# A change to a kernel

A Trainium2 kernel in raw Bass. Each change is traced through the code before it is run; then its result is given, and at the end why.

## The inputs

From the reference program:

~~~python
D_MODEL = 1024
BATCH = 1
SEQ = 1024
DEPTH = 2
DEC_BATCH = 8
DEC_SEQ = 8
PAST_LEN = 8192
PAGE_SIZE = 128
N_EVEN = (DEPTH + 1) // 2
N_ODD = DEPTH // 2
HEAD_DIM = 64
SB_HEADS = 8
SB_WIDTH = SB_HEADS * HEAD_DIM
SB_BLOCK = 128
SSM_WIDTH = D_MODEL // 2
SSM_GROUP = 16
SSM_GROUPS = SSM_WIDTH // SSM_GROUP
SSM_STATE = 64
DIL_PATTERNS = ((128, 1), (512, 4), (2048, 16))
DIL_HEADS = 4
DIL_WIDTH = DIL_HEADS * HEAD_DIM
DIL_BLOCK = 128
ML_HEADS = 4
ML_HEAD_DIM = 128
ML_WIDTH = ML_HEADS * ML_HEAD_DIM
ML_CHUNK = 64
D_FF = 4 * D_MODEL
ROPE_THETA = 10000.0
LN_EPS = 1e-5
DN_ALPHA = (2 * DEPTH) ** 0.25
DN_BETA = (8 * DEPTH) ** -0.25
EVEN_IN = 3 * SB_WIDTH + SSM_WIDTH
EVEN_OUT = SB_WIDTH + SSM_WIDTH
ODD_IN = 3 * len(DIL_PATTERNS) * DIL_WIDTH + 4 * ML_WIDTH + 2 * ML_HEADS
ODD_OUT = DIL_WIDTH + ML_WIDTH
kernel_name = "hybrid_sb_s5_dilated_mlstm_step"
~~~

The reference program's inputs, by name, type and shape:

~~~text
x_prompt: float32 [1, 1024, 1024]
x_sample: float32 [8, 8, 1024]
cache_sb_kv: float32 [1, 640, 128, 2, 8, 64]
state_ssm: float32 [1, 8, 2, 32, 64]
cache_dil0_kv: float32 [1, 8, 128, 2, 4, 64]
cache_dil1_kv: float32 [1, 8, 512, 2, 4, 64]
cache_dil2_kv: float32 [1, 8, 2048, 2, 4, 64]
state_mlstm_c: float32 [1, 8, 4, 128, 128]
state_mlstm_n: float32 [1, 8, 4, 128]
state_mlstm_m: float32 [1, 8, 4]
page_table: int32 [8, 64]
w_in_even: float32 [1, 1024, 2048]
w_out_even: float32 [1, 1024, 1024]
sb_bias: float32 [1, 8]
ssm_lambda_re: float32 [1, 32, 64]
ssm_lambda_im: float32 [1, 32, 64]
ssm_log_dt: float32 [1, 32]
ssm_b_re: float32 [1, 32, 64, 16]
ssm_b_im: float32 [1, 32, 64, 16]
ssm_c_re: float32 [1, 32, 16, 64]
ssm_c_im: float32 [1, 32, 16, 64]
ssm_d: float32 [1, 32, 16]
ssm_w_glu: float32 [1, 512, 512]
w_in_odd: float32 [1, 1024, 4360]
w_out_odd: float32 [1, 768, 1024]
mlstm_b_if: float32 [1, 2, 4]
ln_mix_g: float32 [2, 1024]
ln_mix_b: float32 [2, 1024]
ln_ffn_g: float32 [2, 1024]
ln_ffn_b: float32 [2, 1024]
ffn_w1: float32 [2, 1024, 4096]
ffn_w2: float32 [2, 4096, 1024]
~~~

## The kernel

This version passes the check below. Parts that the changes do not touch are left out, as marked.

~~~python
from contextlib import ExitStack
import numpy as np
import concourse.bass as bass
import concourse.mybir as mybir
F32 = mybir.dt.float32
I32 = mybir.dt.int32
F32R = mybir.dt.float32r
ALU = mybir.AluOpType
ACT = mybir.ActivationFunctionType
AX = mybir.AxisListType
P = 128
SEQ = 1024
DB, DS = 8, 8
NSMP = DB * DS
# ... lines 15 to 29 left out
def next_left(nc):
    return (nc._sbuf_addr_for_side("left") + 31) // 32 * 32
class Kernel:
    def __init__(self, nc, io, ctx):
        self.nc, self.io, self.ctx = nc, io, ctx
        self.ident = ctx.enter_context(nc.sbuf_tensor("ident", [P, P], F32))
        self.eps = ctx.enter_context(nc.sbuf_tensor("eps", [P, 1], F32))
        self.sems, self.late = [], []
        self.x = self.xT = None
        self.x_given = [io["x_prompt"][0, t * P:(t + 1) * P, :] for t in range(TT - 1)] + [io["x_sample"].rearrange("b s d -> (b s) d")]
# ... lines 40 to 46 left out
        return self.nc.alloc_sbuf_tensor_at(name, [P, KD, NT], F32R, offset=self.xT_at)
    def sem(self, name):
        self.sems.append(self.nc.alloc_semaphore(name))
        return self.sems[-1]
    def late_sem(self, name, value):
        sem = self.nc.alloc_semaphore(name)
# ... lines 53 to 59 left out
    def __init__(self, raw_at, first, second):
        self.raw_at, self.pieces = raw_at, (first, second)
# ... lines 62 to 65 left out
    def __init__(self, K, name, shape, source, side="right", at=None):
        self.K, self.source, self.ctx = K, source, ExitStack()
        if at is None:
            self.w = self.ctx.enter_context(K.nc.sbuf_tensor(name, shape, F32, side=side))
        else:
            self.w = K.nc.alloc_sbuf_tensor_at(name, shape, F32, offset=at)
        self.ready = K.nc.alloc_semaphore(name + "_ld")
# ... lines 73 to 83 left out
    def __init__(self, eng, sem, base=0):
        self.eng, self.sem, self.n, self.base = eng, sem, 0, base
# ... lines 86 to 93 left out
def turn_and_project(K, T, xH, xL, qT_at, uT_at, I, space):
    nc, io = K.nc, K.io
    w_in = io["w_in_even"][0].rearrange("(k p) n -> p k n", p=P)
    RING, PIECES, NB = 4, 4, 6
    PK = KD // PIECES
    with ExitStack() as ctx:
        sb = lambda name, shape, dt=F32: ctx.enter_context(nc.sbuf_tensor("pe_" + name, shape, dt))
        at = lambda name, offset, dt: nc.alloc_sbuf_tensor_at("pe_" + name, [P, KD, HALF], dt, offset=offset)
# ... lines 102 to 298 left out
    def __init__(self, K, ctx):
        self.K = K
        sb = lambda name, shape, dt=F32: ctx.enter_context(K.nc.sbuf_tensor("si_" + name, shape, dt, side="right"))
        self.table = sb("table", [1, DB * NPAGES], I32)
        self.bias, self.mask = sb("bias", [P, 1]), sb("mask", [P, 2, 4, NSMP])
        self.hmask, self.sel = sb("hmask", [P, 2, P]), sb("sel", [P, 4, 2 * DS])
        self.table_loaded, self.loaded, self.cleared = K.sem("si_tab"), K.sem("si_ld"), K.sem("si_clr")
        self.kv_loaded = [[K.sem(f"si_kv{i}_{b}") for b in range(2)] for i in range(SLOTS)]
        self.cache = K.io["cache_sb_kv"][0].rearrange("n (p r) c h d -> n p r (c h d)", r=2)
        self.kv = []
# ... lines 309 to 315 left out
    def load(self, sp):
        io = self.K.io
        sp.dma_start(self.table[:, :], io["page_table"].rearrange("b n -> (b n)").rearrange("(a n) -> a n", a=1)).then_inc(self.table_loaded, 16)
        for c, b, at, src in row_blocks():
            for hh in range(2):
                p = at + DS * hh
                sp.dma_start(self.bias[p:p + DS, :], io["sb_bias"][0, 2 * c + hh:2 * c + hh + 1].partition_broadcast(DS)).then_inc(self.loaded, 16)
            sp.dma_start(self.mask[at:at + 2 * DS, :, :, :], io["c_smask"][:, src:src + 2 * DS].rearrange("m p a k -> p m a k")).then_inc(self.loaded, 16)
        sp.wait_ge(self.cleared, 2)
        for c, b, at, src in row_blocks():
            sp.dma_start(self.hmask[at:at + 2 * DS, b, :], io["c_hmask"][src:src + 2 * DS, P * c:P * (c + 1)]).then_inc(self.loaded, 16)
            sp.dma_start(self.sel[at:at + 2 * DS, c, :], io["c_sel"][src:src + 2 * DS, :]).then_inc(self.loaded, 16)
        sp.wait_ge(self.table_loaded, 16)
# ... lines 329 to 351 left out
def stick_both(K, T, I, factors):
    nc, io = K.nc, K.io
    blocks = prompt_blocks()
    NB, NU, CH = len(blocks), 2 * len(blocks), PIECE * P
    with ExitStack() as ctx:
        sb = lambda name, shape, dt=F32: ctx.enter_context(nc.sbuf_tensor("ss_" + name, shape, dt))
        newacc = sb("newacc", [P, 4, P])
        places = [next_left(nc)]
# ... lines 360 to 367 left out
        kv, kv_loaded, bias, mask, hmask, sel = I.kv, I.kv_loaded, I.bias, I.mask, I.hmask, I.sel
# ... lines 369 to 385 left out
        to = ctx.enter_context(nc.psum_tensor("ss_to", [P, 512], F32))
        op = to[:, CH:CH + P]
        S = {n: K.sem("ss_" + n) for n in (
            "set", "qbd", "zn", "dve", "wn", "wnt", "wntc", "pvn", "newacc", "k_turned", "logits",
            "share", "kept", "summed", "weights", "w_turned", "wT_ready", "pv_done", "om", "sel", "out", "znc", "nkept", "nsh")}
# ... lines 391 to 400 left out
        first = lambda k: blocks[k][3] == blocks[k][1] + 1
# ... lines 402 to 795 left out
SG, SC, SS = 32, 16, 64
SJ = SG * SS // P
# ... lines 798 to 804 left out
LC = DS
NCH = SEQ // LC
NC = NCH + DB
QUARTER = 4
LAGS = [(0, 3), (3, 3), (6, 2)]
class SpaceInputs:
    def __init__(self, K, ctx):
        self.K = K
        sb = lambda name, shape: ctx.enter_context(K.nc.sbuf_tensor("s5i_" + name, shape, F32, side="right"))
        self.lam, self.ldt, self.ssm_d = sb("lam", [P, 2, SJ]), sb("ldt", [P, SJ]), sb("d", [P, 4])
        self.bn = sb("bn", [P, 2, SJ, SC])
        self.loaded = K.nc.alloc_semaphore("s5i_ld")
    LOADS = 7
    def load(self, sp):
        io, ld = self.K.io, self.loaded
        flat = lambda n: io[n][0].rearrange("g p -> (g p)").rearrange("(j p) -> p j", p=P)
        with self.K.nc.allow_non_contiguous_dma(reason="small"):
            sp.dma_start(self.lam[:, 0, :], flat("ssm_lambda_re"), allow_slow_non_contiguous=True).then_inc(ld, 16)
            sp.dma_start(self.lam[:, 1, :], flat("ssm_lambda_im"), allow_slow_non_contiguous=True).then_inc(ld, 16)
            for half in range(2):
                src = io["ssm_log_dt"][0].rearrange("(j a) -> a j", a=2)[half]
                sp.dma_start(self.ldt[half * SS:(half + 1) * SS, :], src.partition_broadcast(SS), allow_slow_non_contiguous=True).then_inc(ld, 16)
            for r, n in enumerate(("ssm_b_re", "ssm_b_im")):
                sp.dma_start(self.bn[:, r], io[n][0].rearrange("(j a) p c -> (a p) j c", a=2)).then_inc(ld, 16)
            sp.dma_start(self.ssm_d[:, :], io["ssm_d"][0].rearrange("(q g) c -> (g c) q", q=4), allow_slow_non_contiguous=True).then_inc(ld, 16)
class SpaceFactors:
    def __init__(self, K, I, ctx):
        self.K, self.I = K, I
        sb = lambda name, shape: ctx.enter_context(K.nc.sbuf_tensor("s5f_" + name, shape, F32, side="right"))
        self.cf, self.pw = sb("cf", [P, 24, SJ]), sb("pw", [P, 2, LC + 1, SJ])
        self.bb, self.tmpb = sb("bb", [P, 2, SJ, SC]), sb("tmpb", [P, SJ, SC])
        self.m8 = self.cf[:, 3, :]
        self.dt_set, self.lrdt_set, self.mag_set, self.red_set, self.trig_set, self.own = (
            K.sem("s5f_" + n) for n in ("dt", "lrdt", "mag", "red", "trig", "own"))
        self.pad_own, self.pad_zero = K.sem("s5f_pad"), K.sem("s5f_pz")
        self.c_loaded, self.h0_loaded = K.nc.alloc_semaphore("s5f_cld"), K.nc.alloc_semaphore("s5f_h0ld")
# ... lines 841 to 844 left out
    def load(self, sp):
        io = self.K.io
        with self.K.nc.allow_non_contiguous_dma(reason="small"):
            for r, n in enumerate(("ssm_c_re", "ssm_c_im")):
                for dup in range(2):
                    sp.dma_start(self.cn[:, r, :, dup, :], io[n][0].rearrange("(q g) c p -> (g c) q p", q=4)).then_inc(self.c_loaded, 16)
        sp.dma_start(self.h0n[:, :, :], io["state_ssm"][0].rearrange("b r g p -> (b r) (g p)").rearrange("q (j s) -> q j s", j=SJ)).then_inc(self.h0_loaded, 16)
# ... lines 852 to 889 left out
        a.activation(m8, lrdt, ACT.Exp, scale=float(LC)).then_inc(self.mag_set, 1)
# ... lines 891 to 991 left out
    nc, io = K.nc, K.io
# ... lines 993 to 995 left out
        sb = lambda name, shape, dt=F32: ctx.enter_context(nc.sbuf_tensor("s5_" + name, shape, dt))
# ... lines 997 to 1014 left out
        W = LC * SJ * SC
# ... lines 1016 to 1018 left out
        G = [g.rearrange("p (r n) -> p r n", r=2) for g in (work[:, 0, 0:2 * QUARTER * NCH],
                                                            cpad[:, :, :, :].rearrange("p r j c -> p (r j c)"))]
# ... lines 1021 to 1023 left out
        S = {n: K.sem("s5_" + n) for n in ("padz", "kz", "caz", "own",
                                           "cturn", "cS", "hturn", "h0", "wturn", "bT", "kd", "KT", "xd", "xc", "cat", "ca",
                                           "tapped", "rin", "pin", "scan", "pback", "Hset", "Hn", "yd", "yc", "lastr", "fin", "fturn", "osem", "sto")}
# ... lines 1027 to 1168 left out
                    v.sem_inc(S["fin"], 1)
# ... lines 1170 to 1269 left out
    nc, io = K.nc, K.io
# ... lines 1271 to 1273 left out
        sb = lambda name, shape: ctx.enter_context(nc.sbuf_tensor("gp_" + name, shape, F32))
        wg, sq, y = T["wg"], sb("sq", [P, 4, NT]), sb("y", [P, 4, NT])
        banks = [ctx.enter_context(nc.psum_tensor(f"gp_b{i}", [P, 512], F32)) for i in range(8)]
        cubic, sig, gelu, done, gates, fin = (K.sem("gp_" + n) for n in ("cub", "sig", "gelu", "done", "gate", "fin"))
# ... lines 1278 to 1280 left out
        places = lambda x, s: x[:, tokens(s)].rearrange("p (t k) -> p t k", k=NC)
# ... lines 1282 to 1332 left out
def project_and_norm(K, tag, weights, kt, residual, gain, bias, high_part, low, ahead, given=None, high_w=None):
    nc, io = K.nc, K.io
    LAG = 2
    with ExitStack() as ctx:
        sb = lambda name, shape: ctx.enter_context(nc.sbuf_tensor(f"{tag}_{name}", shape, F32))
# ... lines 1338 to 1348 left out
        centred, scaled, normed, turned, high, split = (K.sem(f"{tag}_{n}") for n in ("cen", "scl", "nrm", "trn", "high", "low"))
# ... lines 1350 to 1352 left out
                def load(t):
                    sp.dma_start(K.x[0:rows_of(t), t, :], residual[t]).then_inc(x_loaded[t], 16)
# ... lines 1355 to 1533 left out
def feed_forward(K, tag, layer, xH, xL, first_w1, gain, bias, rows, behind=None):
    nc, io = K.nc, K.io
    w1d = io["ffn_w1"][layer].rearrange("(k p) n -> p k n", p=P)
    w2d = io["ffn_w2"][layer].rearrange("(c f p) n -> c p f n", f=FC // P, p=P)
    UP, DOWN = KF * 3, 2 * TT
    flat = lambda ap: ap.rearrange("p a b -> p (a b)")
    HSLOTS = 3
    with ExitStack() as ctx:
        sb = lambda name, shape, dt=F32: ctx.enter_context(nc.sbuf_tensor(f"{tag}_{name}", shape, dt))
# ... lines 1543 to 1561 left out
        dn_b = [ctx.enter_context(nc.psum_tensor(f"{tag}_d{i}", [P, 512], F32)) for i in range(4)]
# ... lines 1563 to 1590 left out
        first = lambda i, c: isinstance(i, int) and i == 0 and c == 0
# ... lines 1592 to 1913 left out
WINDOWS = ((128, 1), (512, 4), (2048, 16))
DILH = 4
# ... lines 1916 to 1923 left out
    r, at = t * P // (SEQ // step), t * P % (SEQ // step)
# ... lines 1925 to 1927 left out
        self.K, self.G, self.weights, self.ahead = K, G, weights, ahead
# ... lines 1929 to 1931 left out
        first = SEQ - WINDOWS[0][0]
# ... lines 1933 to 1944 left out
        K, G, nc = self.K, self.G, self.K.nc
        at = lambda name, shape, offset, dt=F32: nc.alloc_sbuf_tensor_at("dp_" + name, shape, dt, offset=offset)
# ... lines 1947 to 1965 left out
    def load(self, sp):
        self.weights.start(sp)
        sp.dma_start(self.wv[:, :, :], self.w_in[:, :, 2 * DW:3 * DW]).then_inc(self.v_loaded, 16)
        sp.dma_start(self.rope[:, :, :, :], self.K.io["c_rope"][0]).then_inc(self.rope_ld, 16)
    def sync(self, sp):
        G = self.G
# ... lines 1972 to 2076 left out
        G = self.G
# ... lines 2078 to 2088 left out
    nc, io = K.nc, K.io
# ... lines 2090 to 2095 left out
    before = [tile_tokens(g - 1, t).start >= tile_step(g - 1) for t in range(NTL)]
    with ExitStack() as ctx:
        sb = lambda name, shape: ctx.enter_context(nc.sbuf_tensor(tag + name, shape, F32))
# ... lines 2099 to 2103 left out
        places = G["split"][g]
        wh, wl = fp32r("wh", [P, KD, 2 * DW], places["wh"]), fp32r("wl", [P, KD, 2 * DW], places["wl"])
        xh, xl = ([fp32r(f"{n}{i}", [P, KD, P], places[n][i]) for i in range(2)] for n in ("xh", "xl"))
        z, pT = sb("z", [P, 2, DILH, 2 * P]), sb("pT", [P, DILH, 2 * P])
# ... lines 2108 to 2110 left out
        mask = sb("mask", [P, 2 * P])
# ... lines 2112 to 2116 left out
        ld, qk_done, v_done, products, rotated, v_copied, turned, copied, v_stored, q_kept = (
            K.sem(tag + n) for n in ("ld", "qk", "v", "ab", "rot", "vc", "trn", "cp", "vs", "qkp"))
        mask_ld, logits, z_ready, m_ready, exps, probs, lse_ready, w_turned, pT_ready, out_done, o_copied, l_turned, l_copied, dv, lg = (
            K.sem(tag + n) for n in ("mld", "lgt", "z", "m", "e", "p", "lse", "t", "pT", "o", "oc", "lt", "lc", "dv", "lg"))
# ... lines 2121 to 2337 left out
                def keep_sums(u):
                    a.wait_ge(l_turned, u + 1)
                    a.activation(lseT[:, tile_tokens(g - 1, u)], l_b, ACT.Copy).then_inc(l_copied, 1)
# ... lines 2341 to 2380 left out
def last_prompt_and_rows(K, G, weights, next_weights, first_keys):
# ... lines 2382 to 2384 left out
    NTL, ZN = SEQ // P, 3
# ... lines 2386 to 2389 left out
    with ExitStack() as ctx:
# ... lines 2391 to 2409 left out
        ld, pe_s, dv, ac, st, zeroed = (K.sem("mr_" + n) for n in ("ld", "pe", "dv", "ac", "st", "zero"))
# ... lines 2411 to 2416 left out
        with nc.Block() as block:
# ... lines 2418 to 2510 left out
            def _(v):
# ... lines 2512 to 2524 left out
                def scale(u):
# ... lines 2526 to 2651 left out
def dilated_combine(K, tag, oT, lse, cT, slices, beside=None):
    nc, io = K.nc, K.io
    ntok = cT.shape[2]
    with ExitStack() as ctx:
        sb = lambda name, shape: ctx.enter_context(nc.sbuf_tensor(tag + name, shape, F32))
        mx, sel, t = sb("mx", [DILH, ntok]), sb("sel", [P, 2, P]), sb("t", [P, 512])
        ex, w = [sb(f"e{g}", [DILH, ntok]) for g in range(3)], sb("w", [P, ntok])
        banks = [ctx.enter_context(nc.psum_tensor(f"{tag}b{i}", [P, 512], F32)) for i in range(6)]
        ld, dv, e_, wr, br, us, centred, summed, logs, normed = (
# ... lines 2661 to 2663 left out
        if beside:
            mkT, first_keys, w_keys, w_next = beside
            key_b = [ctx.enter_context(nc.psum_tensor(f"{tag}k{i}", [P, 512], F32)) for i in range(2)]
            keys_done, keys_kept, moved = (K.sem(tag + n) for n in ("kd", "kk", "mv"))
        with nc.Block() as block:
# ... lines 2669 to 2738 left out
            def _(pe):
# ... lines 2740 to 2749 left out
                for i, (pair, n0, nn) in enumerate(units):
                    if i >= 2:
                        pe.wait_ge(us, i - 1)
                    for g in range(3):
                        rows = slice(32 * g, 32 * g + DILH)
# ... lines 2755 to 2759 left out
MH, MD = 4, 128
MW = MH * MD
MC0 = 9 * DW
# ... lines 2763 to 2768 stand in the diff
    mqT, mkT, kn, ve, og = G["mqT"], G["mkT"], G["kn"], G["ve"], G["og"]
    SLABS = [("k", MC0 + MW + MSLAB, 1)]
# ... lines 2771 to 2788 left out
    NB = 4
    groups = range(3)
    NK = P + NSMP
    NKV = 3 * DB
    per_class = [min(WINDOWS[g][1], DS) for g in groups]
    rows = [io[f"cache_dil{g}_kv"][0].rearrange("b (n r) s h d -> b n r s (h d)", r=WINDOWS[g][1]) for g in groups]
# ... lines 2795 to 2798 left out
    with ExitStack() as ctx:
        sb = lambda name, shape: ctx.enter_context(nc.sbuf_tensor("mp_" + name, shape, F32))
        slab = [first_slab.w, sb("w1", [P, KD, MSLAB])]
        w_loaded = [first_slab.ready, K.sem("mp_w1l")]
        banks = [ctx.enter_context(nc.psum_tensor(f"mp_b{i}", [P, 512], F32)) for i in range(NB)]
# ... lines 2804 to 2810 stand in the diff
        s_ = sb("s", [P, 2, DB, DS, DILH])
        mask, z = sb("mask", [NSMP, 3, NK]), sb("z", [NSMP, DILH, NK])
# ... lines 2813 to 2817 left out
        pT = [[pT0[:, 0:4], pT0[:, 4:8]], [pT1[0][:, :, :, :], pT1[1][:, :, :, :]], [pT2[:, 0:4], pT2[:, 4:8]]]
# ... lines 2819 to 2825 left out
        n_b = [s_bank[1 + i][0:NSMP, 0:2 * NSMP].rearrange("p (a k) -> p a k", a=2) for i in range(2)]
# ... lines 2827 to 2830 left out
        q_out, mask_ld, mult, red, pv = (K.sem("mp_" + n) for n in ("qo", "mk", "mu", "red", "pv"))
        k_ld, q_ld = ([K.sem(f"mp_{n}{i}") for i in range(SETS)] for n in ("kl", "ql"))
        v_ld = [K.sem(f"mp_vl{i}") for i in range(2)]
        raw, centred, exps, scaled, logs, lse_set, turned, l_turned, probs, lse_out, new_out, new_kept, fin, dv = (
            K.sem("mp_" + n) for n in ("raw", "cen", "exp", "scl", "log", "lse", "trn", "ltr", "prb", "lo", "no", "nk", "fin", "dv"))
        cleared, rows_ld, zeroed, masked, gathered = (K.sem("mp_" + n) for n in ("clr", "rld", "zero", "msk", "gat"))
# ... lines 2837 to 2844 left out
        with nc.Block() as block:
            @block.sync
            def _(sp):
# ... lines 2848 to 2865 left out
                for j in range(4):
                    at = slice(QUAD * j, QUAD * (j + 1))
                    sp.dma_start(hm[at, :], io["c_hmask"][0:QUAD, 0:DW]).then_inc(rows_ld, 16)
# ... lines 2869 to 2874 stand in the diff
                p.wait_ge(ones, 1)
                for half in range(2):
                    p.memset(pT[1][half].rearrange("p b c r -> p (b c r)"), 0.0).then_inc(zeroed, 1)
                p.wait_ge(zeroed, 2)
                for n in range(NKV):
# ... lines 2880 to 2884 left out
                    k4 = kc[n % SETS][:, 0:c * DW].rearrange("p (c e) -> p c e", c=c).unsqueeze(1).to_broadcast([P, DS // c, c, DW])
# ... lines 2886 to 2891 stand in the diff
                    s, kind, f, n = units[i]
# ... lines 2893 to 2981 left out
            def _(a):
# ... lines 2983 to 2998 left out
                def load(s):
                    col = SLABS[s][1]
                    a.dma_start(slab[s % 2][:, :, :], w_in[:, :, col:col + MSLAB]).then_inc(w_loaded[s % 2], 16)
# ... lines 3002 to 3025 left out
                def keep_sums(g):
                    a.wait_ge(l_turned, g + 1)
                    a.activation(G["lseTs"][g][:, :], l_b, ACT.Copy).then_inc(lse_out, 1)
# ... lines 3029 to 3073 left out
            def _(v):
# ... lines 3075 to 3094 left out
                def scale(g):
# ... lines 3096 to 3132 left out
def mlstm_states(K, G, ahead):
    nc, io = K.nc, K.io
    mqT, mkT, kn, ve, og, Mrow, cols, wold = (G[n] for n in ("mqT", "mkT", "kn", "ve", "og", "Mrow", "cols", "wold"))
    units = [(c, h) for c in range(NCK) for h in range(MH)]
    NU = len(units)
    W, L, RING = MD + 1, TT - 1, 4
# ... lines 3139 to 3141 left out
    def sample_at(s, j):
        h, off = divmod(s - j, PER)
# ... lines 3144 to 3184 stand in the diff
        with nc.Block() as block:
            @block.sync
            def _(sp):
# ... lines 3188 to 3194 stand in the diff
                    sp.dma_start(craw[:, h % 2], io["state_mlstm_c"][0, :, h].rearrange("b v k -> v b k")).then_inc(cl[h % 2], 16)
# ... lines 3196 to 3210 stand in the diff
                sp.wait_ge(dil_kept, 1)
                ahead.start(sp)
                running(4)
                running(5)
# ... lines 3215 to 3224 left out
                sp.wait_ge(s_sto, 1)
                sp.dma_start(io["mlstm_n_sample"][0].rearrange("b h k -> (b h) k"), sns[:, :]).then_inc(sto, 16)
            @block.tensor
            def _(pe):
# ... lines 3229 to 3253 stand in the diff
                        pe.wait_ge(hc, u)
                    pe.transpose(h_b[:, :], hg[:, u % 2, :], K.ident[:, :]).then_inc(ht, 1)
# ... lines 3256 to 3274 left out
                def sample_values(h):
# ... lines 3276 to 3278 left out
                    for b in range(DB):
                        pe.matmul(sv_b[:, 1, :], qm[:, b, :], sCT[:, h % 2, b, :], start=(b == 0), stop=(b == DB - 1))
                    pe.matmul(sv_b[:, 0, :], spT[:, :], ve[0:NSMP, L, h, :], start=True, stop=True).then_inc(s_nd, 1)
                def new_states(h, i):
                    b0, b1 = GROUPS[i]
                    if i == 0:
                        pe.wait_ge(kr, h + 1)
                        if h >= 1:
                            pe.wait_ge(ur, 3 * h)
                    if i == 2:
                        pe.wait_ge(ur, 3 * h + 1)
                    for b in range(b0, b1):
                        mm = pe.matmul(su_b[i % 2][:, b - b0, :], kwm[:, b, :], ve[0:NSMP, L, h, :], start=True, stop=True)
                    mm.then_inc(pd, 1)
                def sample_turn(h):
                    pe.wait_ge(s_hr, h + 1)
                    pe.transpose(sh_b[:, 0:NSMP], shg[:, :], K.ident[0:NSMP, 0:NSMP]).then_inc(s_ht, 1)
                def state_out(h, q):
                    if q == 1:
                        pe.wait_ge(co, 2 * h + 1)
                    else:
                        pe.wait_ge(ur, 3 * h + 3)
                    for b in range(4):
                        mm = pe.transpose(t_b[:, b, :], sCT[:, h % 2, 4 * q + b, 0:MD], K.ident[:, :])
                    mm.then_inc(to, 1)
# ... lines 3304 to 3310 left out
                for s in range(STEPS):
                    if s < NU:
                        scores(s)
                    if 1 <= s <= NU:
                        values(s - 1)
                    if 3 <= s < NU + 3:
                        turn(s - 3)
                    if sample_at(s, 8) is not None:
                        new_states(sample_at(s, 8), 2)
                    if sample_at(s, 0) is not None:
                        sample_scores(sample_at(s, 0))
                    for q in range(2):
                        if sample_at(s, 9 + q) is not None:
                            state_out(sample_at(s, 9 + q), q)
                        if sample_at(s, 3 + q) is not None:
                            state_in(sample_at(s, 3 + q), q)
                    if sample_at(s, 5) is not None:
                        sample_values(sample_at(s, 5))
                    if s == 4:
                        spread_shares()
                    if sample_at(s, 6) is not None:
                        if s == 6:
                            pe.wait_ge(d_us, 2)
                        new_states(sample_at(s, 6), 0)
                        new_states(sample_at(s, 6), 1)
                    if sample_at(s, 7) is not None:
                        sample_turn(sample_at(s, 7))
                pe.wait_ge(cu, NU)
                for h in range(MH):
                    mm = pe.transpose(s_b[:, h, :], CT[:, h, 0:MD], K.ident[:, :])
                mm.then_inc(c_done, 1)
# ... lines 3342 to 3354 stand in the diff
                    for b in range(DB):
                        ins = p.tensor_copy(qm[:, b, b * DS:(b + 1) * DS], mqT[:, h, SEQ + b * DS:SEQ + (b + 1) * DS])
                    ins.then_inc(pre, 1)
                def place_keys(h):
                    if h >= 1:
                        p.wait_ge(pd, 3 * h)
                    p.tensor_tensor(wsm[:, :], bmask[:, :], cols[0:NSMP, L, 3, h:h + 1].to_broadcast([NSMP, DB]), ALU.mult).then_inc(wsr, 1)
                    p.wait_ge(wsr, h + 1)
# ... lines 3363 to 3370 stand in the diff
                for u in range(2, NU):
                    c, h = units[u]
                    if h == 1 and 2 <= c + 1 < NCK:
                        add_mask(c + 1)
# ... lines 3375 to 3384 left out
            def _(v):
# ... lines 3386 to 3400 left out
                def dilated_outputs(pair):
# ... lines 3402 to 3407 left out
                    v.sem_inc(d_us, 1)
                v.memset(CT[:, :, :].rearrange("p a b -> p (a b)"), 0.0).then_inc(c0, 1)
                def weights(u):
                    v.wait_ge(ex, u + 1)
# ... lines 3412 to 3428 stand in the diff
                    step(v.reciprocal(f, d))
                    if u >= 2:
                        v.wait_ge(ht, u - 1)
                    v.scalar_tensor_tensor(hg[:, u % 2, :], n[:, 0:MD], f, og[:, c, h * MD:(h + 1) * MD], ALU.mult, ALU.mult).then_inc(hr, 1)
# ... lines 3433 to 3442 left out
                def sample_outputs(h):
# ... lines 3444 to 3452 left out
                    v.scalar_tensor_tensor(shg[:, :], snm[:, 0:MD], f, og[0:NSMP, L, h * MD:(h + 1) * MD], ALU.mult, ALU.mult).then_inc(s_hr, 1)
                def decay(h):
                    c = sCT[:, h % 2, :, :]
                    step(v.tensor_tensor(c, c, wold[:, h, NCK:NE].unsqueeze(2).to_broadcast([P, DB, W]), ALU.mult))
                def add_states(h, i):
# ... lines 3458 to 3466 stand in the diff
                    if s < NU:
                        weights(s)
# ... lines 3469 to 3475 stand in the diff
                        sample_weights(sample_at(s, 3))
                    if sample_at(s, 6) is not None:
# ... lines 3478 to 3486 left out
                        dilated_outputs(1)
# ... lines 3488 to 3495 stand in the diff
            @block.scalar
            def _(a):
                def state_in(h, q):
# ... lines 3499 to 3503 left out
                    if q == 1:
                        a.activation(sCT[:, h % 2, :, MD:W], nT[:, :, h:h + 1], ACT.Copy).then_inc(cin, 1)
                def sample_exponents(h):
                    a.wait_ge(ms_, h + 1)
                    a.activation(se[:, :], se[:, :], ACT.Exp, bias=cols[0:NSMP, L, 0, h:h + 1], scale=-1.0).then_inc(s_ex, 1)
# ... lines 3509 to 3514 stand in the diff
                    a.wait_ge(to, 2 * h + q + 1)
                    if h == 0 and q == 0:
                        a.wait_ge(d_us, 2)
                    a.activation(scs[:, h % 2, 4 * q:4 * q + 4, :], t_b[:, :, :], ACT.Copy).then_inc(co, 1)
                load_exp_and_ln(nc)
                for s in range(STEPS):
                    if s < NU:
                        c, h = units[s]
# ... lines 3523 to 3529 stand in the diff
                    if s == 0:
                        a.wait_ge(nin, 1)
                        a.activation(nT[:, :, :].rearrange("p b h -> p (b h)"), sh_b[:, 0:DB * MH], ACT.Copy).then_inc(nTr, 1)
                        a.wait_ge(nTr, 1)
                    if sample_at(s, 8) is not None:
# ... lines 3535 to 3540 stand in the diff
                        if sample_at(s, 4 + q) is not None:
                            state_in(sample_at(s, 4 + q), q)
                    if 1 <= s <= NU:
                        u = s - 1
                        c, h = units[u]
# ... lines 3546 to 3552 stand in the diff
                            a.activation(dex[g][:, :], lseTs[g][:, :], ACT.Exp).then_inc(d_e, 1)
                    elif s == 2:
                        a.wait_ge(d_sum, 1)
# ... lines 3556 to 3567 left out
def program(nc, io):
    with ExitStack() as ctx:
        K = Kernel(nc, io, ctx)
        with ExitStack() as even:
# ... lines 3572 to 3602 left out
            with nc.sbuf_tensor("po0_wh1", [P, 4, D], F32R) as second:
# ... lines 3604 to 3631 left out
        G["Mrow"], G["cols"], G["wold"] = (kept.enter_context(nc.sbuf_tensor(n, shape, F32)) for n, shape in (
            ("Mrow", [MH, NT]), ("cols", [P, TT, 4, MH]), ("wold", [P, MH, NE])))
        G["Mrow_kept"] = nc.dram_tensor("Mrow_kept", (MH, SEQ), F32, kind="Internal").ap()
# ... lines 3635 to 3697 left out
class FirstChunk(Ahead):
    def __init__(self, K, layer):
        super().__init__(K, f"w1_{layer}", [P, KD * FC], K.io["ffn_w1"][layer].rearrange("(k p) n -> p k n", p=P)[:, :, 0:FC], side="left")
        self.high_at = next_left(K.nc)
        self.high = self.ctx.enter_context(K.nc.sbuf_tensor(f"w1h_{layer}", [P, KD, FC], F32R, side="left"))
        self.low_at = next_left(K.nc)
        self.low = self.ctx.enter_context(K.nc.sbuf_tensor(f"w1l_{layer}", [P, KD, FC], F32R, side="left"))
        self.high_set, self.low_set, self.early = K.sem(f"w1h_{layer}"), K.sem(f"w1l_{layer}"), K.sem(f"w1e_{layer}")
        self.banks = [self.ctx.enter_context(K.nc.psum_tensor(f"up{layer}_{i}", [P, 512], F32)) for i in range(4)]
        self.next_source = K.io["ffn_w1"][layer].rearrange("(k p) n -> p k n", p=P)[:, :, FC:2 * FC]
# ... lines 3708 to 3801 left out
~~~

## The check

Each version is built for the chip and then run in the instruction-level simulator with its race detector on. The run must end, and the outputs must be finite and agree with the reference within bounds. A version can fail by a data race, a semaphore race, a deadlock, NaN or inf, wrong values, a read of memory that it has not written, or a refusal by the build. The simulator fills memory that was never written with NaN and refuses most reads of bytes that still belong to an earlier tile.

## Change 1, to the kernel above

~~~diff
--- before.py
+++ after.py
@@ -2763,6 +2763,32 @@
 NCK = SEQ // P
 NE = NCK + DB
 MSLAB = 256
+class StateInputs:
+    BYTES = 8192
+    def __init__(self, K, at):
+        nc, self.io, self.at = K.nc, K.io, at
+        places = [("first", [P, MH, P]), ("mask", [P, P]), ("selh", [MH, MH, P]), ("smask", [NSMP, NSMP]),
+                  ("bmask", [NSMP, DB]), ("nraw", [DB * MH, P]), ("dsel", [DILH, 2, P])]
+        tiles = []
+        for name, shape in places:
+            tiles.append(nc.alloc_sbuf_tensor_at("mi_" + name, shape, F32, offset=at))
+            at += (4 * int(np.prod(shape[1:])) + 31) // 32 * 32
+        assert at <= self.at + self.BYTES
+        self.first, self.mask, self.selh, self.smask, self.bmask, self.nraw, self.dsel = tiles
+        self.mask_ld, self.first_ld, self.tables_ld, self.dsel_ld, self.masked = (
+            K.sem("mi_" + n) for n in ("ld", "m0", "tab", "sel", "msk"))
+    def load(self, sp, Mrow_kept):
+        sp.dma_start(self.first[:, :, :], Mrow_kept[:, 0:P].partition_broadcast(P)).then_inc(self.first_ld, 16)
+        sp.dma_start(self.mask[:, :], self.io["c_mlmask"]).then_inc(self.mask_ld, 16)
+        sp.dma_start(self.nraw[:, :], self.io["state_mlstm_n"][0].rearrange("b h k -> (b h) k")).then_inc(self.tables_ld, 16)
+        sp.dma_start(self.selh[:, :, :], self.io["c_selh"]).then_inc(self.tables_ld, 16)
+        sp.dma_start(self.smask[:, :], self.io["c_mlmask_s"]).then_inc(self.tables_ld, 16)
+        sp.dma_start(self.bmask[:, :], self.io["c_bmask"]).then_inc(self.tables_ld, 16)
+        sp.dma_start(self.dsel[:, :, :], self.io["c_selpair"]).then_inc(self.dsel_ld, 16)
+    def add_first(self, p):
+        p.wait_ge(self.first_ld, 16)
+        p.wait_ge(self.mask_ld, 16)
+        p.tensor_tensor(self.first[:, :, :], self.first[:, :, :], self.mask[:, :].unsqueeze(1).to_broadcast([P, MH, P]), ALU.add).then_inc(self.masked, 1)
 def mlstm_project(K, G, first_slab):
     nc, io = K.nc, K.io
     w_in = io["w_in_odd"][0].rearrange("(k p) n -> p k n", p=P)
@@ -2804,7 +2830,9 @@
         s_bank = [ctx.enter_context(nc.psum_tensor(f"mp_s{i}", [P, 512], F32)) for i in range(4)]
         done, copied, ones = K.sem("mp_done"), K.sem("mp_copied"), K.sem("mp_one")
         set_size = 4 * DS * DW
+        kc_at = next_left(nc)
         kc2, vc = sb("kc", [P, 2, DS * DW]), sb("vc", [P, 2, DS * DW])
+        state_inputs = G["state_inputs"] = StateInputs(K, kc_at + set_size)
         kc = [kc2[:, 0, :], kc2[:, 1, :], nc.alloc_sbuf_tensor_at("mp_kc2", [P, DS * DW], F32, offset=G["kn_at"])[:, :]]
         qb = [nc.alloc_sbuf_tensor_at(f"mp_qb{i}", [P, DS * DW], F32, offset=at)[:, :]
               for i, at in enumerate((G["og_at"], G["og_at"] + set_size, G["kn_at"] + set_size))]
@@ -2869,6 +2897,8 @@
                     sp.dma_start(gather[at, DS * j:DS * (j + 1)], io["c_sel"][0:QUAD, 0:DS]).then_inc(rows_ld, 16)
                 for n in range(SETS, NKV):
                     keys(n)
+                sp.wait_ge(mult, NKV)
+                state_inputs.load(sp, G["Mrow_kept"])
             @block.gpsimd
             def _(p):
                 p.memset(ve[:, :, :, MD:MD + 1], 1.0).then_inc(ones, 1)
@@ -2886,6 +2916,7 @@
                     p.tensor_tensor(q4, q4, k4, ALU.mult).then_inc(mult, 1)
                 p.wait_ge(mult, NKV)
                 p.memset(kc[0], 0.0).then_inc(zeroed, 1)
+                state_inputs.add_first(p)
             @block.tensor
             def _(pe):
                 def unit(i):
@@ -3144,41 +3175,50 @@
         return h if off == 0 and 0 <= h < MH else None
     with ExitStack() as ctx:
         sb = lambda name, shape: ctx.enter_context(nc.sbuf_tensor("mc_" + name, shape, F32))
-        CT, mask, Mall = sb("CT", [P, MH, W]), sb("mask", [P, P]), sb("Mall", [P, RING, MH, P])
+        ready = G["state_inputs"]
+        CT, later = sb("CT", [P, MH, W]), sb("Mall", [P, RING - 1, MH, P])
+        Mall = [ready.first[:, :, :]] + [later[:, i] for i in range(RING - 1)]
+        mask = ready.mask
         e, pT, kw, hg = (sb(n, [P, 2, P]) for n in ("e", "pT", "kw", "hg"))
         nm, den = sb("nm", [P, 2, W]), sb("den", [P, 2, 2])
         kept_at = G["rows_at"] + 4 * 2 * DB * P
         cs, ns, sns = (nc.alloc_sbuf_tensor_at(name, shape, F32, offset=kept_at + 4 * at) for name, shape, at in (
             ("mc_cs", [P, MH, P], 0), ("mc_ns", [MH, P], MH * P), ("ms_ns", [DB * MH, P], (MH + 1) * P)))
         rows = lambda name, shape: ctx.enter_context(nc.sbuf_tensor("ms_" + name, shape, F32))
+        qm = rows("qm", [P, DB, NSMP])
+        assert next_left(nc) <= ready.at
+        ctx.enter_context(nc.sbuf_tensor("mc_room", [P, (ready.at + ready.BYTES - next_left(nc)) // 4], F32))
         sCT = rows("CT", [P, 2, DB, W])
         craw = nc.alloc_sbuf_tensor_at("ms_craw", [P, 2, DB, P], F32, offset=K.xT_at + 4 * 6 * NT)
         scs = nc.alloc_sbuf_tensor_at("ms_cs", [P, 2, DB, P], F32, offset=G["rows_at"])
-        nraw, nT, nTo = rows("nraw", [DB * MH, P]), rows("nT", [P, DB, MH]), rows("nTo", [P, DB, MH])
-        selh, smask, bmask = rows("selh", [MH, MH, P]), rows("mask", [NSMP, NSMP]), rows("bmask", [NSMP, DB])
-        qm, kwm, wsm = rows("qm", [P, DB, NSMP]), rows("kwm", [NSMP, DB, P]), rows("wsm", [NSMP, DB])
+        nraw, selh, smask, bmask, dsel = ready.nraw, ready.selh, ready.smask, ready.bmask, ready.dsel
+        nT, nTo = rows("nT", [P, DB, MH]), rows("nTo", [P, DB, MH])
+        kwm, wsm = rows("kwm", [NSMP, DB, P]), rows("wsm", [NSMP, DB])
         se, spT, shg, snm, sden = rows("e", [NSMP, NSMP]), rows("pT", [NSMP, NSMP]), rows("hg", [NSMP, P]), rows("nm", [NSMP, W]), rows("den", [NSMP, 2])
         oTs, lseTs, cTs = G["oTs"], G["lseTs"], G["cT"][:, :, SEQ:NT]
-        dmx, dsel, dt_ = rows("dmx", [DILH, NSMP]), rows("dsel", [DILH, 2, P]), rows("dt", [P, NSMP])
+        dmx, dt_ = rows("dmx", [DILH, NSMP]), rows("dt", [P, NSMP])
         dex, dw = ([rows(f"{n}{g}", [DILH, NSMP]) for g in range(3)] for n in ("de", "dw"))
-        d_ld, d_dv, d_cen, d_e, d_sum, d_log, d_nrm, d_wr, d_br, d_us = (
-            K.sem("dd_" + n) for n in ("ld", "dv", "cen", "e", "sum", "log", "nrm", "wr", "br", "us"))
+        d_ld, s_ld, masked = ready.dsel_ld, ready.tables_ld, ready.masked
+        d_dv, d_cen, d_e, d_sum, d_log, d_nrm, d_wr, d_br, d_us = (
+            K.sem("dd_" + n) for n in ("dv", "cen", "e", "sum", "log", "nrm", "wr", "br", "us"))
         bank = lambda name, shape: ctx.enter_context(nc.psum_tensor(name, shape, F32))
-        s_b, n_b, u_b, h_b = bank("mc_s", [P, MH, P]), bank("mc_n", [P, 2, W]), bank("mc_u", [P, W]), bank("mc_h", [P, P])
+        s_b, n0_b, u0_b, h_b = bank("mc_s", [P, MH, P]), bank("mc_n", [P, 2, W]), bank("mc_u", [P, 3, W]), bank("mc_h", [P, P])
+        n_b = [n0_b[:, :, :], u0_b[:, 1:3, :]]
+        u_b = [u0_b[:, 0, :], s_b[:, 2:4, :].rearrange("p a b -> p (a b)")[:, 0:W]]
         t_b, sn_b = bank("ms_t", [P, 4, P]), bank("ms_sn", [P, 512])
         su_b = [bank(f"ms_u{i}", [P, 3, W]) for i in range(2)]
         ss_b = sn_b[0:NSMP, 0:2 * NSMP].rearrange("p (a k) -> p a k", a=2)
         sv_b = sn_b[0:NSMP, 2 * NSMP:2 * NSMP + 2 * W].rearrange("p (a k) -> p a k", a=2)
         sh_b = sn_b[:, 2 * NSMP + 2 * W:3 * NSMP + 2 * W]
         nTo_b = sn_b[0:DB * MH, 2 * NSMP:2 * NSMP + P]
-        ld, sc, ex, er, pr, nd, hr, ht, hc, kwr, ud, cu, dv, fin, c_done, c0 = (
-            K.sem("mc_" + n) for n in ("ld", "sc", "ex", "er", "pr", "nd", "hr", "ht", "hc", "kw", "ud", "cu", "dv", "fin", "cd", "c0"))
+        sc, ex, er, pr, nd, hr, ht, hc, kwr, ud, cu, dv, fin, c_done, c0 = (
+            K.sem("mc_" + n) for n in ("sc", "ex", "er", "pr", "nd", "hr", "ht", "hc", "kw", "ud", "cu", "dv", "fin", "cd", "c0"))
         sto = K.late_sem("mc_sto", 48)
-        n_scaled, masked, dil_kept, m_ld = K.sem("mc_nsc"), K.sem("mc_masked"), K.sem("mc_dk"), [K.sem(f"mc_m{c}") for c in range(RING)]
-        s_ld, tin, cin, s_sc, ms_, s_ex, s_pr, s_nd, ur, s_hr, s_ht, s_hc, pre, to, co, s_sto, nin, kr, pd = (
-            K.sem("ms_" + n) for n in ("ld", "tin", "cin", "sc", "ms", "ex", "pr", "nd", "ur", "hr", "ht", "hc", "pre",
+        n_scaled, dil_kept, m_ld = K.sem("mc_nsc"), K.sem("mc_dk"), [ready.first_ld] + [K.sem(f"mc_m{c}") for c in range(1, RING)]
+        tin, cin, s_sc, ms_, s_ex, s_pr, s_nd, ur, s_hr, s_ht, s_hc, pre, to, co, s_sto, nin, kr, pd = (
+            K.sem("ms_" + n) for n in ("tin", "cin", "sc", "ms", "ex", "pr", "nd", "ur", "hr", "ht", "hc", "pre",
                                        "to", "co", "sto", "nin", "kr", "pd"))
-        qz, wsr, nTr, nk, nTd = (K.sem("ms_" + n) for n in ("qz", "wsr", "nTr", "nk", "nTd"))
+        qz, wsr, nTr, nk = (K.sem("ms_" + n) for n in ("qz", "wsr", "nTr", "nk"))
         cl, st = [K.sem("ms_cl0"), K.sem("ms_cl1")], [K.late_sem(f"ms_st{i}", 32) for i in range(2)]
         spread = su_b[0][:, :, :].rearrange("p a b -> p (a b)")
         share_at = lambda pair, g: spread[:, (3 * pair + g) * NSMP:(3 * pair + g + 1) * NSMP]
@@ -3188,7 +3228,7 @@
                 def running(c):
                     if c >= RING:
                         sp.wait_ge(ex, MH * (c - RING + 1))
-                    sp.dma_start(Mall[:, c % RING], G["Mrow_kept"][:, c * P:(c + 1) * P].partition_broadcast(P)).then_inc(m_ld[c % RING], 16)
+                    sp.dma_start(Mall[c % RING], G["Mrow_kept"][:, c * P:(c + 1) * P].partition_broadcast(P)).then_inc(m_ld[c % RING], 16)
                 def state(h):
                     if h >= 2:
                         sp.wait_ge(tin, 2 * (h - 1))
@@ -3196,15 +3236,8 @@
                 def keep(h):
                     sp.wait_ge(co, 2 * (h + 1))
                     sp.dma_start(io["mlstm_c_sample"][0, :, h].rearrange("b v k -> v b k"), scs[:, h % 2]).then_inc(st[h % 2], 16)
-                sp.dma_start(mask[:, :], io["c_mlmask"]).then_inc(ld, 16)
-                running(0)
-                sp.dma_start(dsel[:, :, :], io["c_selpair"]).then_inc(d_ld, 16)
-                sp.dma_start(nraw[:, :], io["state_mlstm_n"][0].rearrange("b h k -> (b h) k")).then_inc(s_ld, 16)
-                sp.dma_start(selh[:, :, :], io["c_selh"]).then_inc(s_ld, 16)
-                sp.dma_start(smask[:, :], io["c_mlmask_s"]).then_inc(s_ld, 16)
-                sp.dma_start(bmask[:, :], io["c_bmask"]).then_inc(s_ld, 16)
+                state(0)
                 running(1)
-                state(0)
                 running(2)
                 running(3)
                 state(1)
@@ -3229,25 +3262,26 @@
                 def scores(u):
                     c, h = units[u]
                     t = slice(c * P, (c + 1) * P)
-                    if u >= 1:
-                        pe.wait_ge(pr, u)
-                    pe.matmul(s_b[:, 0, :], mkT[:, h, t], mqT[:, h, t], start=True, stop=True).then_inc(sc, 1)
+                    if u >= 2:
+                        pe.wait_ge(pr, u - 1)
+                        pe.wait_ge(cu, u - 1)
+                    pe.matmul(s_b[:, u % 2, :], mkT[:, h, t], mqT[:, h, t], start=True, stop=True).then_inc(sc, 1)
                 def values(u):
                     c, h = units[u]
                     t = slice(c * P, (c + 1) * P)
-                    if u >= 1:
-                        pe.wait_ge(er, u)
-                    else:
+                    if u >= 2:
+                        pe.wait_ge(er, u - 1)
+                    if u == 0:
                         pe.wait_ge(c0, 1)
                     if u >= MH:
                         pe.wait_ge(cu, u - MH + 1)
-                    pe.matmul(n_b[:, 1, :], mqT[:, h, t], CT[:, h, :], start=True, stop=True)
+                    pe.matmul(n_b[u % 2][:, 1, :], mqT[:, h, t], CT[:, h, :], start=True, stop=True)
                     pe.wait_ge(pr, u + 1)
-                    pe.matmul(n_b[:, 0, :], pT[:, u % 2, :], ve[:, c, h, :], start=True, stop=True).then_inc(nd, 1)
+                    pe.matmul(n_b[u % 2][:, 0, :], pT[:, u % 2, :], ve[:, c, h, :], start=True, stop=True).then_inc(nd, 1)
                     pe.wait_ge(kwr, u + 1)
-                    if u >= 1:
-                        pe.wait_ge(cu, u)
-                    pe.matmul(u_b[:, :], kw[:, u % 2, :], ve[:, c, h, :], start=True, stop=True).then_inc(ud, 1)
+                    if u >= 2:
+                        pe.wait_ge(cu, u - 1)
+                    pe.matmul(u_b[u % 2], kw[:, u % 2, :], ve[:, c, h, :], start=True, stop=True).then_inc(ud, 1)
                 def turn(u):
                     pe.wait_ge(hr, u + 1)
                     if u >= 1:
@@ -3342,13 +3376,13 @@
                 pe.wait_ge(hc, NU)
                 pe.transpose(h_b[0:MH, :], CT[:, :, MD:W].rearrange("p a b -> p (a b)"), K.ident[:, :]).then_inc(c_done, 1)
                 pe.wait_ge(s_hc, MH)
-                pe.wait_ge(nTd, 1)
+                pe.wait_ge(nk, MH)
                 pe.transpose(nTo_b, nTo[:, :, :].rearrange("p b h -> p (b h)"), K.ident[:, :]).then_inc(nin, 1)
             @block.gpsimd
             def _(p):
                 def add_mask(c):
                     p.wait_ge(m_ld[c % RING], 16 * (c // RING + 1))
-                    p.tensor_tensor(Mall[:, c % RING], Mall[:, c % RING], mask[:, :].unsqueeze(1).to_broadcast([P, MH, P]), ALU.add).then_inc(masked, 1)
+                    p.tensor_tensor(Mall[c % RING], Mall[c % RING], mask[:, :].unsqueeze(1).to_broadcast([P, MH, P]), ALU.add).then_inc(masked, 1)
                 def place_queries(h):
                     if h >= 1:
                         p.wait_ge(s_nd, h)
@@ -3363,8 +3397,6 @@
                     p.tensor_tensor(kwm[:, :, :], kn[0:NSMP, L, h * MD:(h + 1) * MD].unsqueeze(1).to_broadcast([NSMP, DB, P]),
                                     wsm[:, :].unsqueeze(2).to_broadcast([NSMP, DB, P]), ALU.mult).then_inc(kr, 1)
                 p.memset(qm[:, :, :].rearrange("p a b -> p (a b)"), 0.0).then_inc(qz, 1)
-                p.wait_ge(ld, 16)
-                add_mask(0)
                 add_mask(1)
                 p.wait_ge(qz, 1)
                 p.wait_ge(s_ld, 64)
@@ -3412,17 +3444,17 @@
                     v.wait_ge(sc, u + 1)
                     if u >= 2:
                         v.wait_ge(nd, u - 1)
-                    v.scalar_tensor_tensor(pT[:, u % 2, :], s_b[:, 0, :], MD ** -0.5, e[:, u % 2, :], ALU.mult, ALU.mult).then_inc(pr, 1)
+                    v.scalar_tensor_tensor(pT[:, u % 2, :], s_b[:, u % 2, :], MD ** -0.5, e[:, u % 2, :], ALU.mult, ALU.mult).then_inc(pr, 1)
                 def outputs(u):
                     c, h = units[u]
                     n = nm[:, u % 2, :]
                     v.wait_ge(nd, u + 1)
                     v.wait_ge(n_scaled, u + 1)
-                    v.tensor_tensor(n, n, n_b[:, 0, :], ALU.add).then_inc(er, 1)
+                    v.tensor_tensor(n, n, n_b[u % 2][:, 0, :], ALU.add).then_inc(er, 1)
                     v.wait_ge(er, u + 1)
                     v.wait_ge(ud, u + 1)
                     v.wait_ge(c0, 1)
-                    v.scalar_tensor_tensor(CT[:, h, :], CT[:, h, :], wold[:, h, c:c + 1], u_b[:, :], ALU.mult, ALU.add).then_inc(cu, 1)
+                    v.scalar_tensor_tensor(CT[:, h, :], CT[:, h, :], wold[:, h, c:c + 1], u_b[u % 2], ALU.mult, ALU.add).then_inc(cu, 1)
                     d, f = den[:, u % 2, 0:1], den[:, u % 2, 1:2]
                     step(v.scalar_tensor_tensor(d, n[:, MD:W], -1.0, n[:, MD:W], ALU.mult, ALU.max))
                     step(v.tensor_tensor(d, d, cols[:, c, 2, h:h + 1], ALU.max))
@@ -3458,9 +3490,6 @@
                     b0, b1 = GROUPS[i]
                     v.wait_ge(pd, 3 * h + i + 1)
                     v.tensor_tensor(sCT[:, h % 2, b0:b1, :], sCT[:, h % 2, b0:b1, :], su_b[i % 2][:, 0:b1 - b0, :], ALU.add).then_inc(ur, 1)
-                def keep_sums(h):
-                    v.wait_ge(ur, 3 * h + 3)
-                    v.tensor_copy(nTo[:, :, h:h + 1], sCT[:, h % 2, :, MD:W]).then_inc(nk, 1)
                 for s in range(STEPS):
                     if 2 <= s < NU + 2:
                         outputs(s - 2)
@@ -3469,7 +3498,6 @@
                     if sample_at(s, 8) is not None:
                         add_states(sample_at(s, 8), 1)
                         add_states(sample_at(s, 8), 2)
-                        keep_sums(sample_at(s, 8))
                     if sample_at(s, 1) is not None:
                         sample_exponents(sample_at(s, 1))
                     if sample_at(s, 3) is not None:
@@ -3488,8 +3516,6 @@
                     if sample_at(s, 7) is not None:
                         decay(sample_at(s, 7))
                         add_states(sample_at(s, 7), 0)
-                v.wait_ge(nk, MH)
-                v.sem_inc(nTd, 1)
                 v.wait_ge(c_done, 2)
                 v.tensor_copy(cs[:, :, :], s_b[:, :, :]).then_inc(fin, 1)
                 v.tensor_copy(ns[:, :], h_b[0:MH, :]).then_inc(fin, 1)
@@ -3509,6 +3535,9 @@
                 def keep_sample(h):
                     a.wait_ge(s_ht, h + 1)
                     a.activation(K.xT[:, 2 + h, SEQ:NT], sh_b[:, 0:NSMP], ACT.Copy).then_inc(s_hc, 1)
+                def keep_sums(h):
+                    a.wait_ge(ur, 3 * h + 3)
+                    a.activation(nTo[:, :, h:h + 1], sCT[:, h % 2, :, MD:W], ACT.Copy).then_inc(nk, 1)
                 def state_out(h, q):
                     if h >= 2 and q == 0:
                         a.wait_ge(st[h % 2], 16 * (h // 2))
@@ -3523,7 +3552,7 @@
                         a.wait_ge(masked, c + 1)
                         if s >= 2:
                             a.wait_ge(pr, s - 1)
-                        a.activation(e[:, s % 2, :], Mall[:, c % RING, h, :], ACT.Exp, bias=cols[:, c, 0, h:h + 1], scale=-1.0).then_inc(ex, 1)
+                        a.activation(e[:, s % 2, :], Mall[c % RING][:, h, :], ACT.Exp, bias=cols[:, c, 0, h:h + 1], scale=-1.0).then_inc(ex, 1)
                         if s >= 2:
                             a.wait_ge(ud, s - 1)
                         a.activation(kw[:, s % 2, :], kn[:, c, h * MD:(h + 1) * MD], ACT.Copy, scale=cols[:, c, 3, h:h + 1]).then_inc(kwr, 1)
@@ -3535,6 +3564,8 @@
                         keep_sample(sample_at(s, 8))
                     if sample_at(s, 2) is not None:
                         sample_exponents(sample_at(s, 2))
+                    if sample_at(s, 10) is not None:
+                        keep_sums(sample_at(s, 10))
                     for q in range(2):
                         if sample_at(s, 10 + q) is not None:
                             state_out(sample_at(s, 10 + q), q)
@@ -3546,7 +3577,7 @@
                         a.wait_ge(nd, u + 1)
                         if u >= 2:
                             a.wait_ge(hr, u - 1)
-                        a.activation(nm[:, u % 2, :], n_b[:, 1, :], ACT.Copy, scale=cols[:, c, 1, h:h + 1]).then_inc(n_scaled, 1)
+                        a.activation(nm[:, u % 2, :], n_b[u % 2][:, 1, :], ACT.Copy, scale=cols[:, c, 1, h:h + 1]).then_inc(n_scaled, 1)
                     if s == 1:
                         for g in range(3):
                             a.wait_ge(d_cen, g + 1)
~~~

### Trace

1. Hunks in order.
 - New class `StateInputs`: seven SBUF tiles at a fixed offset, five semaphores, `load`, `add_first`.
 - `mlstm_project`: the object is placed at `kc_at + set_size`. `load` follows `sp.wait_ge(mult, NKV)`, and `add_first` follows the memset of `kc[0]`.
 - `mlstm_states` allocation: `Mall` becomes a list of four, `qm` moves, `mc_room` is added, and the tables come from `ready`.
 - PSUM: `n_b` and `u_b` get two places each, in banks `mc_n`, `mc_u` and `mc_s`. `s_b` uses slots `u % 2`.
 - SP: the early loads are removed and `state(0)` moves up.
 - PE: waits on `pr`, `er` and `cu` are relaxed by one unit, and `nTd` becomes `nk`.
 - Pool: `add_mask(0)` is removed.
 - DVE: new operands; `keep_sums` leaves. ACT: `keep_sums` arrives at offset 10, and `Mall` and `n_b` are indexed anew.

2. Size of `StateInputs`: 2048 + 512 + 2048 + 256 + 32 + 512 + 1024 = 6432 bytes, under `BYTES = 8192`. `set_size` is 4·8·256 = 8192, so the tiles lie exactly in `kc[1]`. The last key set there is n = 22. `sp.wait_ge(mult, NKV)` waits for all 24 products, which are the printed readers of `kc[1]`, so the loads do not race with them. Omitted lines could hold another use of `kc[1]`; none is printed.

3. Does the new layout hold in `mlstm_states`? Before `ready.at` stand `CT` 2080, `later` 6144, four pairs 4096, `nm` 1056, `den` 32 and `qm` 2048, or 15456 bytes in all. The project phase has `w1` 8192 plus `kc[0]` 8192 = 16384 before it, if both start at one base. The assertion then holds, and `mc_room` covers the tiles up to `ready.at + 8192`. Growth is about 9120 − 6432 = 2688 bytes; the total cannot be formed.

4. Counts of the moved loads.
 - `tables_ld` gets four loads, 64, and Pool waits `s_ld` 64.
 - `first_ld` gets 16. `running(4)` adds to 32, and `add_mask(4)` waits 16·2.
 - `masked` is 1 after `add_first` and 2 after `add_mask(1)`, so ACT's `masked, c + 1` keeps its meaning.
 - `add_first` waits for both its operands.
 The store that fills `Mrow_kept` and the semaphore clearing are in omitted lines.

5. `keep_sums` on ACT waits `ur, 3 * h + 3`, the third `add_states` of h. It reads column MD of `sCT[h % 2]`, and the later overwrite of that column is ACT's own `state_in(h + 2)`. Four increments give `nk` = 4, which PE waits for as `nk, MH` before transposing `nTo`. This closes.

6. PSUM capacity: `mc_u` is 3·129·4 = 1548 bytes, one bank. `u_b[1]` is columns 256 to 384 of `mc_s`, and the score slots are columns 0 to 255. No bytes overlap, and all these matmuls are single groups with start and stop, so cleared bits harm no sum. The final transposes into all of `s_b` follow `pe.wait_ge(cu, NU)`. Eight banks remain eight.

7. The Trainium skill, in "PSUM — Partial Sum Buffer", says that a TensorE write and a VectorE or ScalarE access to one bank and quadrant at the same time is an error even at disjoint columns. Bank order must therefore be traced too. First question: can `scores(u)` meet `weights(u-1)` in `mc_s`? For u ≥ 2 PE waits `cu, u - 1`, set by `outputs(u-2)` in DVE step u. DVE runs `weights(u-1)` in step u−1, earlier in its strict FIFO. For u ≥ 2 this closes.

8. For u = 1 both waits are skipped. PE issues `scores(0)` to columns 0–127 and later `scores(1)` to columns 128–255, with no printed wait on `pr`. DVE's `weights(0)` needs `ex` 1 and `sc` 1 and reads columns 0–127. The printed lines leave these two unordered; part of PE's step-0 sample work is omitted, so another pair is needed to be firm.

9. Middle trip, u = 1 in `values`, at PE step 2. PE first issues `scores(2)` after `pr` 1 and `cu` 1. In `values(1)` it waits `pr` 2 and `kwr` 2, then writes `u_b[1]`, in `mc_s` columns 256–384. The `cu` wait there is skipped for u = 1. Meanwhile DVE `weights(2)` waits `ex` 3, `sc` 3 and `nd` 1, and reads `s_b[:, 0, :]` in the same bank.

10. Does anything order that pair? `sc` 3 comes from `scores(2)`, ahead of `values(1)`. `nd` 1 comes from `values(0)`. `ex` 3 comes from ACT step 2, whose exponent waits `pr` 1 before that step's `ud` wait. None needs the `ud` increment of `values(1)`. In the other direction, PE waits only for `pr` 2, which is `weights(1)`, not `weights(2)`. The PE write and the DVE read of `mc_s` are therefore unordered on all 128 partitions. The same holds for u = 3, 5, up to 29: the wait is `cu, u - 1` while DVE may run `weights(u+1)`.

11. Bank `mc_u`: `values(u)` for odd u writes `n_b[1]` beside `u_b[0]`, which `outputs(u-1)` reads. Up to u = 30 the preceding `scores(u+1)` has waited `cu, u`, so it closes. At u = 31 there is no `scores(32)`. PE has waited only `er` 30 and `cu` 28 when it writes `n_b[1]`, while `outputs(30)` may still read `u_b[0]`. This is another unordered pair.

12. Deadlock check: `scores(s)` now needs `outputs(s-2)`, which needs `nd` and `ud` of `values(s-2)`, issued in PE step s−1. The old `values(s-1)` already needed `er, s - 1` from the same `outputs`. No cycle appears in the printed lines.

13. The rest of the code guards by bank. Before the transpose into `nTo_b`, columns 128–255 of `sn_b`, PE waits `s_hc, MH` for readers of `sh_b`, which starts at column 386. The new placement lacks such a guard in steps 8 to 11. The forecast is a PSUM bank conflict, firmest for `u_b[1]` against `weights(u+1)`. Data movement, counts and byte overlaps otherwise look sound. What remains uncertain is how strictly the detector treats disjoint columns, along with the omitted space total.

Verdict before the run: it fails with a data race (chance of passing: 33 in 100).

### Result

The version failed with a data race.

~~~text
PsumBankConflict: PSUM bank conflict (core 0): PE WRITE(mc_s) and the earlier DVE READ(mc_s) both use PSUM bank 0, partitions 0-31, and nothing orders them: the earlier instruction is DVE instruction #2142 and engine PE is only synchronized with DVE instructions through #2140.
Prior Instruction I-34286 : DVE TensorScalarPtr wait:S[mc_sc]>=1 out=[dt.float32@mc_pT_set:[[256, 128], [1, 128]]] in=[dt.float32@mc_s_set:[[512, 128], [1, 128]], 0.08838834764831845, dt.float32@mc_e_set:[[256, 128], [1, 128]]] op0=AluOpType.mult reverse0=False op1=AluOpType.mult reverse1=False apply_transpose=False is_tensor_scalar_addr=False is_scalar_tensor_tensor=True is_tensor_tensor_scan=False negate_second_output=False  update:S[mc_pr]++1
Current Instruction I-33563 :  PE Matmult out=[dt.float32@mc_s_set+128:[[512, 128], [1, 128]]] in=[dt.float32@mqT_31275_set+1088:[[4352, 128], [1, 128]], dt.float32@mkT_31276_set+1088:[[4352, 128], [1, 128]]] start_tensor_calc=True stop_tensor_calc=True tile_size=(128, 128) tile_position=(0, 0)  update:S[mc_sc]++1
~~~

## Trying a fix

Step 8 found it: `scores(1)` writes `mc_s` at +128 while `weights(0)`, DVE #2142, still reads it; PE is synchronized only through #2140. The repair restores `pr, u`. It also gives `n_b` and `u_b` one bank per parity, for the pairs of steps 10 and 11.

~~~diff
--- before.py
+++ after.py
@@ -3203,7 +3203,7 @@
             K.sem("dd_" + n) for n in ("dv", "cen", "e", "sum", "log", "nrm", "wr", "br", "us"))
         bank = lambda name, shape: ctx.enter_context(nc.psum_tensor(name, shape, F32))
-        s_b, n0_b, u0_b, h_b = bank("mc_s", [P, MH, P]), bank("mc_n", [P, 2, W]), bank("mc_u", [P, 3, W]), bank("mc_h", [P, P])
-        n_b = [n0_b[:, :, :], u0_b[:, 1:3, :]]
-        u_b = [u0_b[:, 0, :], s_b[:, 2:4, :].rearrange("p a b -> p (a b)")[:, 0:W]]
+        s_b, n0_b, u0_b, h_b = bank("mc_s", [P, MH, P]), bank("mc_n", [P, 3, W]), bank("mc_u", [P, 3, W]), bank("mc_h", [P, P])
+        n_b = [n0_b[:, 0:2, :], u0_b[:, 0:2, :]]
+        u_b = [n0_b[:, 2, :], u0_b[:, 2, :]]
         t_b, sn_b = bank("ms_t", [P, 4, P]), bank("ms_sn", [P, 512])
         su_b = [bank(f"ms_u{i}", [P, 3, W]) for i in range(2)]
@@ -3263,6 +3263,7 @@
                     c, h = units[u]
                     t = slice(c * P, (c + 1) * P)
+                    if u >= 1:
+                        pe.wait_ge(pr, u)
                     if u >= 2:
-                        pe.wait_ge(pr, u - 1)
                         pe.wait_ge(cu, u - 1)
                     pe.matmul(s_b[:, u % 2, :], mkT[:, h, t], mqT[:, h, t], start=True, stop=True).then_inc(sc, 1)
@@ -3271,5 +3272,5 @@
                     t = slice(c * P, (c + 1) * P)
                     if u >= 2:
-                        pe.wait_ge(er, u - 1)
+                        pe.wait_ge(cu, u - 1)
                     if u == 0:
                         pe.wait_ge(c0, 1)
@@ -3575,5 +3576,5 @@
                         u = s - 1
                         c, h = units[u]
-                        a.wait_ge(nd, u + 1)
+                        a.wait_ge(ud, u + 1)
                         if u >= 2:
                             a.wait_ge(hr, u - 1)
~~~

`mc_s` holds only scores until the end. Each parity bank is read only after `ud, u + 1`, with DVE behind ACT through `n_scaled`, and written again only after `cu, u - 1`. Three rows of `W` take 1548 bytes, so eight banks remain. No cycle appears: the `ud` matmul needs `kwr, u + 1` from ACT's previous step. Sample work near `s == NU`, where `scores` ends, and the moved SBUF tiles could still hide a fault. Chance of passing: 72 in 100.

The patched version passed the check.

The run confirms that the patched version passes the check; it was not run on a chip. The patch cures the fault and keeps both places of `n_b` and `u_b`. It gives up the overlap of `scores(1)` with `weights(0)`, and ACT's copy of `n_b` now waits for `ud`. The regrouped banks were not tested apart from the restored `pr` wait. The `cu, u - 1` wait kept in `scores` no longer guards any buffer in `mc_s`.

## Why change 1 failed

The deciding rule, in the message and in the Trainium skill's page "PSUM — Partial Sum Buffer", goes by bank and partitions, so disjoint columns do not separate the accesses. Before the change, `if u >= 1: pe.wait_ge(pr, u)` protected the bank.

A chip would be harmed if the accesses overlap: the skill page measures a TensorE write with a VectorE read in one bank and quadrant as `PSUM_COLLISION`, disjoint columns included, with colliding reads mostly getting wrong data.

The trace in hindsight. Step 8 decided it: it names the reported pair and finds no printed order. Its doubt about omitted PE work in step 0 is settled, since nothing there supplied the order.

Step 13 put another pair ahead of the reported one in "firmest for `u_b[1]` against `weights(u+1)`": the PE write of the reported pair comes one step before the first write of `u_b[1]`. Step 11 is false in "PE has waited only `er` 30 and `cu` 28": `scores(31)` has already waited `cu` 30. That covers `outputs(29)` but not `outputs(30)`, so its pair stands. The result also settles step 13's doubt about disjoint columns: unordered accesses of two engines to them in one bank and partitions are refused.

The extra pairs of steps 9 to 11 (`u_b[1]` in `mc_s` for odd u from 1 to 29, and `n_b[1]` beside `u_b[0]` at u = 31) follow from the printed waits, but no message reported them. In the patched version `u_b[1]` has left `mc_s`. `n_b` and `u_b` of one parity still share a bank, but that bank is read only after `ud` of its unit and written again only after `cu` of that unit. The space total of step 3 rested on omitted lines, and the build got past it.

To carry over. When a PSUM buffer is doubled inside one bank and the writer's wait is relaxed by one unit, check the new write against the reader of the other half by bank and partitions, starting with the first trips where a guard such as `if u >= 2` skips every wait.
